# A change to a kernel

A Trainium2 kernel in Tile. Each change is traced through the code before it is run; then its result is given, and at the end why.

## The inputs

From the reference program:

~~~python
D_MODEL = 1024
BATCH = 1
SEQ = 512
DEPTH = 1
N_META = 16
GRID_W = 64
NA_WIN_ROWS = 8
NA_WIN_COLS = 16
NA_HEADS = 8
NA_HEAD_DIM = 64
NA_WIDTH = NA_HEADS * NA_HEAD_DIM
GLA_HEADS = 4
GLA_DK = 64
GLA_DV = 128
GLA_KW = GLA_HEADS * GLA_DK
GLA_VW = GLA_HEADS * GLA_DV
GLA_GATE_RANK = 16
GLA_GATE_TAU = 16.0
GLA_CHUNK = 64
MIX_WIDTH = NA_WIDTH + GLA_VW
IN_COLS = 3 * NA_WIDTH + 2 * GLA_KW + 2 * GLA_VW + 2 * GLA_GATE_RANK
D_FF = 2816
CONV_W = 3
RMS_EPS = 1e-6
HEAD_DIM = 64
ATTN_Q_HEADS = D_MODEL // (2 * HEAD_DIM)
ATTN_KV_HEADS = ATTN_Q_HEADS // 4
ATTN_GROUP = ATTN_Q_HEADS // ATTN_KV_HEADS
ATTN_WIDTH = ATTN_Q_HEADS * HEAD_DIM
KV_WIDTH = ATTN_KV_HEADS * HEAD_DIM
WINDOW = 128
BLOCK = 128
ROPE_THETA = 500000.0
ROT_DIM = HEAD_DIM // 4
RWKV_HEADS = D_MODEL // (2 * HEAD_DIM)
RWKV_WIDTH = RWKV_HEADS * HEAD_DIM
DECAY_RANK = 64
ICLR_RANK = 64
GATE_RANK = 128
N_BRANCH = 2
D_FF_2 = 4 * D_MODEL
PLE_DIM = 256
NORM_EPS = 1e-6
GN_EPS = 64e-5
O_Q = 0
def setup_inputs(seed=0):
    out = dict(first_inputs(seed))
    for name, value in second_inputs(seed + 1).items():
        if name != "x":
            out[name + "_2"] = value
    return out
def setup_inputs(seed=0):
    import zlib
    import numpy as np
    out = dict(_drawn_inputs(seed))
    spreads = {}
    factors = {'ffn_conv_b': 3.225,
     'norm_mix_2': 3.439,
     'q_norm_2': 8.0,
     'k_norm_2': 8.0,
     'sink_2': 8.0,
     'w2_2': 6.412,
     'k_k_2': 38.4,
     'k_a_2': 4.629,
     'lnx_w_2': 43.816,
     'lnx_b_2': 64.0,
     'norm_ple_2': 200.0,
     'norm_ffn_2': 8.0,
     'p_2': 6.623,
     'w_ple_gate_2': 8.0,
     'w_ple_2': 6.61}
    for name, (base, spread) in spreads.items():
        noise = np.random.default_rng([zlib.crc32(name.encode()), seed]).standard_normal(out[name].shape)
        drawn = base * np.exp(spread * noise) if base else spread * noise
        out[name] = __import__('jax').numpy.asarray(drawn.astype(out[name].dtype))
    for name, factor in factors.items():
        out[name] = (out[name] * factor).astype(out[name].dtype)
    return out
~~~

## The kernel

This version passes the check below. Parts that the changes do not touch are left out, as marked.

~~~python
from contextlib import ExitStack
import numpy as np
import concourse.bass as bass
import concourse.tile as tile
from concourse import mybir
F32 = mybir.dt.float32
F32R = mybir.dt.float32r
AF = mybir.ActivationFunctionType
ALU = mybir.AluOpType
AX = mybir.AxisListType
PSUM = bass.MemoryType.PSUM
DRAM = bass.MemoryType.DRAM
D = 1024
S = 512
NM = 16
T = NM + S
DFF = 2816
OFF = 12
TF = T - OFF
# ... lines 20 to 28 left out
        for ks, kc in kchunks:
# ... lines 30 to 63 left out
_SRC = {"w_qkv_2": "w_in_2"}
def _pack_w(w, groups, kchunks, rows=None):
    if rows is not None:
        w = w[rows]
    parts = []
    for cols in groups:
        wc = w[:, cols]
        for ks, kc in kchunks:
            b = wc[128 * ks:128 * (ks + kc)].reshape(kc, 128, len(cols))
            parts.append(np.ascontiguousarray(b.transpose(1, 0, 2)).ravel())
    return np.concatenate(parts)
# ... lines 75 to 81 stand in the diff
    _VOFF[_n] = _o
    _o += _c
NV = _o
def _consts():
    f = np.float32
    i = np.arange(128)
    same = (i[:, None] // 64) == (i[None, :] // 64)
    le = (i[:, None] <= i[None, :])
    ge = (i[:, None] >= i[None, :])
    c = {}
    c["ident"] = np.eye(128, dtype=f)
# ... lines 93 to 96 left out
    na = np.zeros((3, 128, 272), f)
# ... lines 98 to 100 left out
    for t, (q0, w0) in enumerate(((0, 0), (16, 8), (48, 32))):
        cq, ck = q0 + ci[:, None], w0 + j[None, :]
        cs = np.clip(cq - 8, 0, 48)
        na[t, :, :256] = np.where((ck >= cs) & (ck < cs + 16), 0.0, BIG)
    c["namask"] = na.transpose(1, 0, 2).reshape(128, 816)
    i6 = np.arange(64)
    for n, rv in (("rmask_f", False), ("rmask_b", True)):
        tok = 63 - i6 if rv else i6
        before = (lambda s_, t_: s_[:, None] > t_[None, :]) if rv else (lambda s_, t_: s_[:, None] < t_[None, :])
# ... lines 110 to 123 left out
_COFF, _NC = {}, [0, 0]
# ... lines 125 to 129 left out
class Ker:
    def __init__(self, tc, ins, dump=None):
        self.tc, self.nc, self.ins = tc, tc.nc, ins
        self.es = ExitStack()
        self.dump = dump or (lambda *a: None)
    def pool(self, name, bufs=1, space=None, es=None):
        kw = {} if space is None else {"space": space}
        return (es or self.es).enter_context(self.tc.tile_pool(name=name, bufs=bufs, **kw))
    def setup(self):
# ... lines 139 to 146 left out
        self.eps = self.cp.tile([128, 1], F32, name="eps")
# ... lines 148 to 152 left out
        self.ident = self.c("ident")
# ... lines 154 to 156 left out
    def v(self, n, i=0):
        o = _VOFF[n] + i
        return self.vec[:, o:o + 1]
# ... lines 160 to 164 left out
    def split(self, hi, lo, src, gain=None, eng=None):
        nc = self.nc
        if gain is None:
            a = nc.scalar.activation(hi, src, AF.Copy)
            v = (eng or nc.vector).tensor_tensor(lo, src, hi, ALU.subtract)
            return [a, v]
        else:
            nc.scalar.activation(hi, src, AF.Copy, scale=gain)
            nc.vector.scalar_tensor_tensor(lo, src, gain, hi, ALU.mult, ALU.subtract)
# ... lines 174 to 180 left out
    def gemm(self, name, hi, lo, splits, cb, pp, rng=None, krng=None, nb=2, each=False, tag="g", late=0):
# ... lines 182 to 196 left out
        for gi in (rng if rng is not None else range(len(plan))):
# ... lines 198 to 202 left out
            if each:
                ps = [pp.tile([128, 512], F32, tag="g", name=f"ps_{name}_{gi}_{s0}") for s0, s1 in splits]
            else:
                pw = pp.tile([128, len(splits), 512], F32, tag=tag, name=f"ps_{name}_{gi}", bufs=nb)
                ps = [pw[:, si] for si in range(len(splits))]
            for off, ks, kc in chunks:
                wh, wl = self.wload(name, off, kc, ncol)
                for k in range(kc):
                    kk = ks + k - k0
                    for pi, (a, b) in enumerate(((wh, hi), (wh, lo), (wl, hi))):
                        bk = b[kk // 4][:, kk % 4] if isinstance(b, tuple) else b[:, kk]
                        for si, (s0, s1) in enumerate(splits):
                            mm = nc.tensor.matmul(
                                ps[si][:ncol, :s1 - s0], a[:, k, :], bk[:, s0:s1],
                                start=(ks == k0 and k == 0 and pi == 0),
                                stop=(ks + k == kend - 1 and pi == 2))
            self.marks.append(self.last + [mm])
            cb(gi, ps if each else pw)
    def part(self, name, gi, ci, ps, hi, lo, s0, s1, first):
        nc = self.nc
        ncol, chunks = _PLANS[name][0][gi]
        off, ks, kc = chunks[ci]
        wh, wl = self.wload(name, off, kc, ncol)
        for k in range(kc):
            kk = ks + k
            for n, (a, b) in enumerate(((wh, hi), (wh, lo), (wl, hi))):
                nc.tensor.matmul(ps[:ncol, :s1 - s0], a[:, k, :], b[kk // 4][:, kk % 4, s0:s1],
                                 start=first and k == 0 and n == 0, stop=not first and k == kc - 1 and n == 2)
    def gemm_outer(self, name, hi, lo, splits, cb, pp, rng):
        nc = self.nc
        plan = _PLANS[name][0]
        for gi in rng:
            ncol, chunks = plan[gi]
            ws = [self.wload(name, off, kc, ncol) + [ks] for off, ks, kc in chunks]
            kn = sum(c[2] for c in chunks)
            for si, (s0, s1) in enumerate(splits):
                ps = pp.tile([128, 512], F32, tag="g", name=f"ps_{name}_{gi}_{si}")
                n = 0
                for wh, wl, ks in ws:
                    for k in range(wh.shape[1]):
                        kk = ks + k
                        for a, b in ((wh, hi), (wh, lo), (wl, hi)):
                            bk = b[kk // 4][:, kk % 4] if isinstance(b, tuple) else b[:, kk]
# ... lines 246 to 252 stand in the diff
            r = pool.tile([128, n], F32, tag="rs_r", name=name + "_r", bufs=1)
        nb = -(-n // 128)
        while n % nb or (n > 512 and nb % 2):
            nb += 1
        bs = n // nb
        ps = pp.tile([128, 512], F32, tag="s", name=f"{name}_ps")
        for i in range(nb):
            for j, a in enumerate(accs):
# ... lines 261 to 267 stand in the diff
            ps = pp.tile([128, 512], F32, tag="s", name=f"{name}_pr{a}")
            for i in range(step):
                nc.tensor.matmul(ps[:, bs * i:bs * i + bs], rc[:, a + i:a + i + 1].to_broadcast([bs, 128]), self.ident[:bs, :bs],
                                 start=True, stop=True)
            nc.scalar.activation(r[:, bs * a:bs * (a + step)], ps[:, :bs * step], AF.Copy)
        return r
    def block1(self, emit):
        nc, tc, ins = self.nc, self.tc, self.ins
        ap, cp = self.ap, self.cp
        ident = self.ident
        es0 = ExitStack()
# ... lines 279 to 281 left out
        pn_ = self.pool("pn", 3, PSUM, esp)
        ps_ = self.pool("ps", 2, PSUM, esp)
# ... lines 284 to 286 left out
        x0T = ins["x0T"]
        u_hi, u_lo = self.act8("u")
        acc = [n0.tile([128, T], F32, name=f"acc0{i}") for i in range(2)]
        rs = nrm.tile([128, T], F32, tag="rs_r", name="rs0")
        rsq = nrm.tile([128, T], F32, tag="rs_acc", name="rsq")
        splits = [(0, 272), (272, 528)]
        def load_x(k):
            xk = n0.tile([128, T], F32, tag="xk", name=f"xk{k}", bufs=3)
            nc.sync.dma_start(xk, x0T[:, k, :])
            self.split(u_hi[k // 4][:, k % 4, :], u_lo[k // 4][:, k % 4, :], xk, self.v("norm_mix_pre", k))
            if k == 0:
                return xk
            if k < 2:
                nc.scalar.activation(acc[k], xk, AF.Square)
            else:
                sq = n0.tile([128, T], F32, tag="rs_sq", name=f"sq0_{k}", bufs=2)
                nc.scalar.activation(sq, xk, AF.Square)
                (nc.gpsimd, nc.vector)[k % 2].tensor_tensor(acc[k % 2], acc[k % 2], sq, ALU.add)
        first = (0, 1, 3)
        pf = [[pl.tile([128, 512], F32, tag=tg, name=f"ps_first{g}_{i}") for i, (pl, tg) in enumerate(((pg, "g"), (pn_, "n")))] for g in first]
        for h in range(2):
# ... lines 308 to 315 left out
            for k in range(4 * h, 4 * h + 4):
                if k > 0:
                    load_x(k)
                for (ncol, wh, wl), pp in zip(ws, pf):
                    for n, (a, b) in enumerate(((wh, u_hi), (wh, u_lo), (wl, u_hi))):
                        for (s0, s1), p in zip(splits, pp):
                            nc.tensor.matmul(p[:ncol, :s1 - s0], a[:, k % 4, :], b[h][:, k % 4, s0:s1], start=(k == 0 and n == 0), stop=(k == 7 and n == 2))
            if h == 0:
                nc.sync.dma_start(self.cst[0], ins["cst"])
        self.cst.append(nrm.tile([128, _NC[1]], F32, name="cst1"))
        nc.sync.dma_start(self.cst[1], ins["cst1"])
        self.rstd_fin(acc, T, None, ps_, "rs0", rs)
        nc.scalar.activation(rsq, rs, AF.Copy, scale=-0.125)
# ... lines 329 to 331 left out
        na = self.pool("na", 2, None, es2)
        ON = na.tile([128, 4, 512], F32, name="ON", bufs=1)
        es1 = ExitStack()
        gl = self.pool("gla", 1, None, es1)
        zT = gl.tile([33, T], F32, name="zT")
        nc.gpsimd.memset(zT[32:33, :], 1.0)
        up = gl.tile([33, 512], F32, name="up")
        nc.sync.dma_start(up, ins["gla_up"])
        qg, kg = {}, {}
        Vg = gl.tile([128, 4, 512], F32, name="Vg")
        Vgm = gl.tile([16, 512], F32, name="Vgm")
        sg = gl.tile([128, 4, T], F32, name="sg")
        ggh = gl.tile([128, 1], F32, name="ggh")
        nc.vector.tensor_scalar(ggh, self.v("gla_out_gain"), 0.5, None, ALU.mult)
        cur = {}
        def cb_gla(gi, si, ps):
            s0, s1 = splits[si]
            n = s1 - s0
            gi, j = (gi + 1) // 2, (gi + 1) % 2
            f = 2 * (gi - 3) + j if gi < 5 else 2 * (gi - 5) + j
            if gi == 0:
                nc.vector.tensor_tensor(zT[:32, s0:s1], ps[:32, :n], rs[:32, s0:s1], ALU.mult)
            elif gi == 1:
                if si == 0:
                    qg[j] = gl.tile([128, T], F32, tag="qg", name=f"qg{j}")
                nc.vector.scalar_tensor_tensor(qg[j][:, s0:s1], ps[:, :n], 0.125, rs[:, s0:s1], ALU.mult, ALU.mult)
            elif gi == 2:
                if si == 0:
                    kg[j] = gl.tile([128, T], F32, tag="kg", name=f"kg{j}")
# ... lines 361 to 367 stand in the diff
                    pt = pg.tile([128, 4, 128], F32, tag="g", name=f"pvt{f}")
                    for i in range(4):
                        nc.tensor.transpose(pt[:, i, :], vT[:, 16 + 128 * i:144 + 128 * i], ident)
                    nc.scalar.activation(Vg[:, :, 128 * f:128 * f + 128], pt, AF.Copy)
                    pm = pg.tile([128, 512], F32, tag="g", name=f"pvm{f}")
                    nc.tensor.transpose(pm[:16, :128], vT[:, 0:16], ident)
# ... lines 374 to 380 stand in the diff
                nc.vector.scalar_tensor_tensor(sg[:, f, s0:s1], sg[:, f, s0:s1], 1.0, gT[:, s0:s1], ALU.add, ALU.mult)
        tri = [self.c("tri_f"), self.c("tri_b")]
        gm = self.c("gmask").rearrange("p (d t) -> p d t", d=2)
        TT = [(128, 16 + 128 * i) for i in range(4)] + [(16, 0)]
        upv = up.rearrange("p (d h) -> p d h", d=2)
        def gla(p):
            las = []
            for i, (m, o) in enumerate(TT):
                px = ps_.tile([128, 512], F32, tag="s", name=f"pla{p}{i}")
                pxv = px[:m, :256].rearrange("p (d h) -> p d h", d=2)
                nc.tensor.matmul(pxv, zT[:, o:o + m], upv[:, :, 128 * p:128 * p + 128], start=True, stop=True)
                la = gl.tile([128, 256], F32, tag="SS", name=f"la{p}{i}", bufs=9)
                t1 = gl.tile([128, 256], F32, tag="KEt", name=f"lat{p}{i}", bufs=5)
                nc.scalar.activation(t1[:m], px[:m, :256], AF.Abs)
                nc.vector.tensor_scalar(la[:m], px[:m, :256], 0.0, None, ALU.min)
                las.append((la, t1))
            for (la, t1), (m, o) in zip(las, TT):
                last = nc.scalar.activation(t1[:m], t1[:m], AF.Exp, scale=-1.0)
            with tc.issue_after(last.ins):
                for (la, t1), (m, o) in zip(las, TT):
                    nc.scalar.activation(t1[:m], t1[:m], AF.Ln, bias=1.0)
            for (la, t1), (m, o) in zip(las, TT):
                nc.vector.tensor_tensor(la[:m], la[:m], t1[:m], ALU.subtract)
            las = [x[0] for x in las]
            QS = [gl.tile([128, T], F32, tag=f"QS{h}", name=f"QS{p}{h}") for h in range(2)]
            KI = [gl.tile([128, T], F32, tag=f"KI{h}", name=f"KI{p}{h}") for h in range(2)]
            KE = [gl.tile([128, T], F32, tag=f"KE{h}", name=f"KE{p}{h}") for h in range(2)]
            DEC = gl.tile([128, 2, 9], F32, tag="DEC", name=f"DEC{p}")
            for d in range(2):
                pb = ps_.tile([128, 512], F32, tag="s", name=f"pb{p}{d}")
                pbm = ps_.tile([128, 512], F32, tag="s", name=f"pbm{p}{d}")
                cs = slice(128 * d, 128 * d + 128)
# ... lines 413 to 420 stand in the diff
                nc.scalar.activation(iE[:, :16], pbm[:, :16], AF.Exp, scale=-1.0 / 16)
# ... lines 422 to 431 stand in the diff
            KEt = []
            for i, (m, o) in enumerate(TT):
                pt = ps_.tile([128, 2, 128], F32, tag="s", name=f"pke{p}{i}")
                for d in range(2):
                    nc.tensor.transpose(pt[:m, d, :], KE[d][:, o:o + m], ident)
                t = gl.tile([128, 2, 128], F32, tag="KEt", name=f"KEt{p}{i}", bufs=5)
                nc.scalar.activation(t[:m], pt[:m], AF.Copy)
                KEt.append(t)
            SS = [gl.tile([128, 2, 128], F32, tag="SS", name=f"SS{p}{c}", bufs=9) for c in range(9)]
            nc.gpsimd.memset(SS[0][:, 0, :], 0.0)
            nc.gpsimd.memset(SS[8][:, 1, :], 0.0)
            hh = [slice(64 * e, 64 * e + 64) for e in range(2)]
            vcs = [slice(256 * p + 128 * e, 256 * p + 128 * e + 128) for e in range(2)]
            for i in range(8):
                for d, c in ((0, i), (1, 8 - i)):
                    if d == 0 or i == 0:
                        pd = ps_.tile([128, 2, 128], F32, tag="s", name=f"pds{p}{i}{d}")
# ... lines 449 to 456 left out
                    nc.vector.scalar_tensor_tensor(SS[cn][:, d, :], SS[c][:, d, :], DEC[:, d, c:c + 1], pd[:, d, :], ALU.mult, ALU.add)
            ssq = gl.tile([128, 5, 2], F32, tag="gss", name=f"gss{p}")
            nc.gpsimd.memset(ssq, 1.0)
            ons = []
            for i, (m, o) in enumerate(TT):
                on = gl.tile([128, 2, 128], F32, tag="KEt", name=f"gon{p}{i}", bufs=5)
                for e in range(2):
                    am = gl.tile([128, 2, 128], F32, tag="am", name=f"am{p}{i}{e}", bufs=2)
                    at = gl.tile([128, 128], F32, tag="at", name=f"at{p}{i}{e}", bufs=4)
                    pa = ps_.tile([128, 2, 128], F32, tag="s", name=f"pa{p}{i}{e}")
                    for d in range(2):
                        nc.tensor.matmul(pa[:m, d, :m], KI[d][hh[e], o:o + m], QS[d][hh[e], o:o + m], start=True, stop=True)
                    nc.vector.tensor_tensor(am[:m, :, :m], pa[:m, :, :m], gm[:m, :, :m], ALU.mult)
                    nc.vector.tensor_tensor(at[:m, :m], am[:m, 0, :m], am[:m, 1, :m], ALU.add)
                    po = ps_.tile([128, 128], F32, tag="s", name=f"po{p}{i}{e}")
                    V = Vg[:, i, vcs[e]] if i < 4 else Vgm[:, vcs[e]]
                    nc.tensor.matmul(po[:m], at[:m, :m], V, start=True, stop=False)
                    for cc in range(2 if i < 4 else 1):
                        r, c = (hh[cc], 1 + 2 * i + cc) if i < 4 else (slice(0, 16), 0)
                        n = min(m, 64)
                        for d in range(2):
                            nc.tensor.matmul(po[r], QS[d][hh[e], o + n * cc:o + n * cc + n], SS[c][hh[e], d, :], start=False, stop=d == 1)
                    nc.scalar.activation(on[:m, e, :], po[:m], AF.Square, accum_out=ssq[:m, i, e:e + 1])
                    nc.vector.tensor_copy(on[:m, e, :], po[:m])
                ons.append(on)
            nc.scalar.activation(ssq, ssq, AF.Sqrt, bias=self.eps, scale=1.0 / 128)
            nc.vector.reciprocal(ssq, ssq)
            cur["on"] = ons, ssq
        def gla_out(p):
            HP = slice(2 * p, 2 * p + 2)
            ons, ssq = cur["on"]
            for i, (m, o) in enumerate(TT):
                on = ons[i]
                nc.vector.tensor_tensor(on[:m], on[:m], ssq[:m, i].rearrange("p (h o) -> p h o", o=1).to_broadcast([m, 2, 128]), ALU.mult)
                pt = ps_.tile([128, 2, 128], F32, tag="s", name=f"pot{p}{i}")
                for e in range(2):
                    nc.tensor.transpose(pt[:, e, :m], on[:m, e, :], ident[:m, :m])
                y = gl.tile([128, 2, 128], F32, tag="gy", name=f"gy{p}{i}", bufs=1)
                nc.vector.scalar_tensor_tensor(y[:, :, :m], pt[:, :, :m], ggh, sg[:, HP, o:o + m], ALU.mult, ALU.mult)
                self.split(mixg[0][:, HP, o:o + m], mixg[1][:, HP, o:o + m], y[:, :, :m])
# ... lines 497 to 533 stand in the diff
                        pt = pg.tile([128, 4, 128], F32, tag="g", name=f"pvw{p}{hf}")
                        for i in range(4):
                            ct, b = 2 * hf + i // 2, i % 2
# ... lines 537 to 586 stand in the diff
            tc.cur_priority -= n * 1000000
        gemm = lambda cb, *g: self.gemm_outer("w_in", u_hi, u_lo, splits, cb, pg, g)
        triple = lambda p: range(13 + 3 * p, 16 + 3 * p)
        qg[0] = gl.tile([128, T], F32, tag="qg", name="qg0")
        kg[0] = gl.tile([128, T], F32, tag="kg", name="kg0")
        dst = (zT[:32], qg[0], kg[0])
        for i, (s0, s1) in enumerate(splits):
            for t, p in zip(dst, pf):
                o, x = t[:, s0:s1], p[i][:t.shape[0], :s1 - s0]
                (nc.vector.tensor_copy(o, x) if i else nc.scalar.activation(o, x, AF.Copy))
        nc.vector.tensor_tensor(zT[:32], zT[:32], rs[:32], ALU.mult)
        nc.vector.scalar_tensor_tensor(qg[0], qg[0], 0.125, rs, ALU.mult, ALU.mult)
        nc.vector.tensor_tensor(kg[0], kg[0], rs, ALU.mult)
# ... lines 600 to 615 left out
        pl = self.pool("ple", 1, None, es2)
        pp = pl.tile([128, 2, S], F32, name="pp")
        nc.sync.dma_start(pp, ins["pT"])
        p_hi, p_lo = [pl.tile([128, 2, S], F32R, name="p" + x) for x in ("_hi", "_lo")]
        self.split(p_hi, p_lo, pp)
        def cb_p(k, ps):
            t = pl.tile([128, S], F32, tag="pe", name=f"ple{k}", bufs=2)
            nc.scalar.activation(t, ps[0], AF.Copy)
            nc.sync.dma_start(self.pled[k], t)
        tc.cur_priority += 3000000
        self.gemm("w_ple_2", p_hi, p_lo, [(0, S)], cb_p, pg, each=True)
# ... lines 627 to 634 stand in the diff
            psm = ps_.tile([128, 4, 16], F32, tag="s", name=f"psm{e}")
            rr = slice(64 * e, 64 * e + 64)
            for p in range(4):
                nc.tensor.matmul(psm[:16, p, :], QM[rr, p, :], KM[rr, p, :], start=True, stop=True)
            nc.scalar.activation(pmq.rearrange("q (p e) k -> q p e k", e=2)[:, :, e, :], psm[:16], AF.Copy)
        mm_ = na2.tile([16, 8, 1], F32, name="mm_")
        msum = na2.tile([16, 8, 1], F32, name="msum")
        nc.vector.tensor_reduce(mm_, pmq, AX.X, ALU.min)
        nc.vector.tensor_tensor(pmq, pmq, mm_.to_broadcast([16, 8, 16]), ALU.subtract)
        nc.scalar.activation(pmq, pmq, AF.Exp, scale=-1.0)
        nc.vector.tensor_reduce(msum, pmq, AX.X, ALU.add)
        nc.vector.reciprocal(msum, msum)
# ... lines 647 to 679 stand in the diff
            self.dump("mixg_" + nn, mixg[i])
        esp.close()
        pg = self.pool("pgf", 6, PSUM, es0)
        ps_ = self.pool("psf", 2, PSUM, es0)
        fp = self.pool("ffn", 2, None, es0)
        nr2 = self.pool("nr2", 1, None, es0)
        h1 = fp.tile([128, 8, TF], F32, name="h1", bufs=1)
        mx = fp.tile([128, 8, TF], F32, name="mixs", bufs=1)
        HT = TF // 2
        sp1 = [(OFF, OFF + HT), (OFF + HT, T)]
        sp2 = [(0, HT), (HT, TF)]
# ... lines 691 to 694 left out
        fa, fb = self.act4("fa"), [fp.tile([128, 4, T], F32R, name="fb" + x, bufs=1) for x in ("_hi", "_lo")]
        f_hi, f_lo = zip(fa, fb)
        f_hi, f_lo = [tuple(t[:, :, :TF] for t in x) for x in (f_hi, f_lo)]
        def sumsq(acc, x, first, name, late):
            n = x.shape[-1]
            if first:
                nc.scalar.activation(acc, x, AF.Square)
            else:
                sq = nr2.tile([128, T], F32, tag="rs_sq", name="sq_" + name, bufs=2)
                nc.scalar.activation(sq[:, :n], x, AF.Square)
                eng = nc.vector if late else nc.gpsimd
                eng.tensor_tensor(acc, acc, sq[:, :n], ALU.add)
        def mix_half(a):
            s0, s1 = sp2[a]
            def cb(k, ps):
                nc.scalar.activation(mx[:, k, s0:s1], ps[0][:, :HT], AF.Copy)
                sumsq(acc1[:, s0:s1], mx[:, k, s0:s1], k == 0, f"m{k}{a}", True)
            self.gemm("w_o", (mixn[0], mixg[0]), (mixn[1], mixg[1]), [sp1[a]], cb, pg, each=True, late=0 if a else 6)
        def post_half(a):
            s0, s1 = sp2[a]
            self.rstd_fin(acc1[:, s0:s1], HT, nrm, ps_, f"rs1{a}", r1[:, s0:s1])
            for k in range(8):
                xk = nr2.tile([128, T], F32, tag="xk", name=f"xk2_{k}{a}", bufs=2)[:, :HT]
                nc.sync.dma_start(xk, x0T[:, k, OFF + s0:OFF + s1])
                nc.gpsimd.tensor_tensor(mx[:, k, s0:s1], mx[:, k, s0:s1], r1[:, s0:s1], ALU.mult)
                nc.vector.scalar_tensor_tensor(h1[:, k, s0:s1], mx[:, k, s0:s1], self.v("norm_mix_post", k), xk, ALU.mult, ALU.add)
# ... lines 721 to 732 left out
        st = {}
# ... lines 734 to 736 left out
        def cb_ffn(gi, ps, halves=sp2):
# ... lines 738 to 764 left out
        H = S // 2
# ... lines 766 to 786 left out
    def block2_pre(self):
# ... lines 788 to 793 left out
        self.rs = self.cp.tile([128, S], F32, name="rsh")
# ... lines 795 to 815 left out
    def front(self, pg, ps_):
        nc = self.nc
        H = S // 2
# ... lines 819 to 842 left out
    def block2(self, out):
        nc, tc, ins = self.nc, self.tc, self.ins
        ident, v, c = self.ident, self.v, self.c
        es0 = ExitStack()
        pg = self.pool("pg2", 2, PSUM, es0)
        ps_ = self.pool("ps2", 2, PSUM, es0)
# ... lines 849 to 855 left out
        rs = self.rs
# ... lines 857 to 863 left out
        WA = rk.tile([128, S], F32, name="WA")
        GL = self.hacc
# ... lines 866 to 876 left out
        both = ((nc.scalar.activation, (AF.Copy,)), (nc.vector.tensor_copy, ()))
        ev = lambda e, o, i: both[e][0](o, i, *both[e][1])
        H = [slice(64 * e, 64 * e + 64) for e in range(2)]
# ... lines 880 to 882 left out
        R, Kt, V, gate = {}, {}, {}, {}
# ... lines 884 to 891 left out
        def shift(gi, z, eng=nc.vector):
            if gi < 2:
                mi, dst = 12 + gi, (WA, GL)[gi]
            else:
                p, j = (gi - 2) // 3, (gi - 2) % 3
                mi = (4 + p, p, 8 + p)[j]
                dct, nm, bf = ((Kt, "zk", 1), (R, "zr", 1), (V, "zv", 2))[j]
                dst = dct[p] = rk.tile([128, S], F32, tag=nm, name=f"{nm}{p}", bufs=bf)
# ... lines 900 to 915 left out
        def prep(p):
            st = {}
# ... lines 918 to 935 left out
            sq = tmp(f"ksq{p}")
# ... lines 937 to 943 left out
            nb = tmp(f"knb{p}")
# ... lines 945 to 952 left out
            for d in range(2):
# ... lines 954 to 967 left out
                iE = rk.tile([128, S], F32, tag="iEr", name=f"iEr{p}{d}", bufs=1)
# ... lines 969 to 988 left out
                for hf in ((0, 1), (1, 0))[d]:
# ... lines 990 to 993 left out
                    for e in range(2):
                        rr = slice(64 * e, 64 * e + 64)
                        pp = ps_.tile([128, 4, 128], F32, tag="s", name=f"pP{p}{d}{hf}{e}")
# ... lines 997 to 1001 left out
                for e in range(2):
                    for b in range(2):
                        r0 = 64 * (1 - e) + 32 * b
# ... lines 1005 to 1031 left out
        def finish(p, st, u, PCs, XH, LF, M, pool=pa_, tag="a"):
# ... lines 1033 to 1039 left out
            for e in range(2):
                for b in range(2):
                    r0 = 64 * (1 - e) + 32 * b
                    nc.sync.dma_start(M[e][r0:r0 + 32, :, :, 32 * b:32 * b + 32].rearrange("p d c t -> p (d c) t"), sv[e, :, b].rearrange("u s t -> s u t"))
            AXt = LF[:, 0:16, :].rearrange("p (d c) t -> p d c t", d=2)
            R = [slice(64 * (1 - e), 64 * (1 - e) + 32) for e in range(2)]
            Q = [slice(64 * (1 - e) + 32, 64 * (1 - e) + 64) for e in range(2)]
# ... lines 1047 to 1064 left out
        def chain(p, st, u, PCs, XH, LF, M):
# ... lines 1066 to 1085 left out
            for s in range(8):
# ... lines 1087 to 1093 left out
                if s > 0:
# ... lines 1095 to 1097 left out
                    w0, w = w, rk.tile([128, 2, 64], F32, tag="w", name=f"w{p}{s}", bufs=2)
# ... lines 1099 to 1128 left out
                    Sn = rk.tile([128, 2, 64], F32, tag="S", name=f"S{p}{s}", bufs=2)
# ... lines 1130 to 1141 left out
            sq = yt.rearrange("p (c v) -> p c v", c=8)
# ... lines 1143 to 1149 left out
            for e in range(2):
                rr = slice(64 * e, 64 * e + 64)
                for a in range(2):
                    nc.vector.tensor_tensor(YT[64 * a:64 * a + 64, :, rr], Yp[rr, a], sp[rr, a].to_broadcast([64, 4, 64]), ALU.mult)
            pt = pc_.tile([128, 4, 128], F32, tag="y", name=f"pyt{p}")
# ... lines 1155 to 1165 left out
        QT = self.ap.tile([128, 4, 512], F32, tag="act4", name="QT", bufs=6)
        KV = self.ap.tile([128, 2112], F32, tag="act4", name="KV", bufs=6)
        KVv = KV[:, :1024].rearrange("p (i c) -> p i c", i=4)
        def qkv():
            for gi, (ncol, chunks) in enumerate(_PLANS["w_qkv_2"][0]):
# ... lines 1171 to 1179 left out
                for i in range(4):
                    if gi < 2:
                        ov = QT[:, i, :].rearrange("p (j g d) -> p g j d", j=4, g=2)[:, gi]
# ... lines 1183 to 1187 left out
        def qknorm():
            cosv = c("cos").rearrange("p (i o d) -> p i o d", i=4, o=1)
            sinv = c("sin").rearrange("p (i o d) -> p i o d", i=4, o=1)
            for i in range(4):
                for nm, X, H, go in (("q", QT[:, i].rearrange("p (h d) -> p h d", h=8), 8, 0),
                                     ("k", KVv[:, i, 0:128].rearrange("p (h d) -> p h d", h=2), 2, 64)):
                    jk = tmp(f"jk{nm}{i}", "ft")
                    jv = jk[:, :64 * H].rearrange("p (h d) -> p h d", h=H)
                    nc.scalar.activation(jv, X, AF.Square)
                    ss = b2.tile([128, H, 1], F32, tag="ss" + nm, name=f"ss{nm}{i}", bufs=2)
# ... lines 1198 to 1211 left out
        def attention(fp):
# ... lines 1213 to 1234 left out
            pTs = [m2[:, 384 * i:384 + 384 * i] for i in range(4)]
            n_ = 0
            for n in range(4):
# ... lines 1238 to 1240 left out
                nm = b2.tile([128, 8], F32, tag="nm", name=f"nm{n}", bufs=2)
                sm = b2.tile([128, 8], F32, tag="asm", name=f"asm{n}", bufs=2)
                for j in range(4):
                    pSs = []
                    for g in range(2):
                        rr = slice(64 * g, 64 * g + 64)
# ... lines 1247 to 1250 left out
                    for g, pS in enumerate(pSs):
                        h, col = 4 * g + j, 2 * j + g
                        s, pT = sn[n_ % 5][:, :128 * nk], pTs[n_ % 4][:, :128 * nk]
# ... lines 1254 to 1260 left out
                        po = pS[:, 384:448]
# ... lines 1262 to 1296 left out
        st = prep(0)
# ... lines 1298 to 1300 left out
        st = prep(1)
# ... lines 1302 to 1304 left out
        st = prep(2)
# ... lines 1306 to 1308 left out
        st = prep(3)
# ... lines 1310 to 1342 left out
        acc = fp.tile([128, S], F32, tag="rs_acc", name="acc4", bufs=1)
# ... lines 1344 to 1351 left out
        def half(hf):
# ... lines 1353 to 1394 left out
        st = {}
# ... lines 1396 to 1400 left out
    def sqacc(self, acc, x, first, pool, name, n=TF):
# ... lines 1402 to 1404 left out
        else:
            sq = pool.tile([128, T], F32, tag="rs_sq", name="sq_" + name, bufs=2)
# ... lines 1407 to 1442 left out
def build(nc, arrays, out):
    ins = {k: nc.dram_tensor(f"in_{k}", a.shape, F32, kind="ExternalInput").ap() for k, a in arrays.items()}
# ... lines 1445 to 1461 left out
~~~

## The check

Each version is built for the chip and then run in the instruction-level simulator with its race detector on. The run must end, and the outputs must be finite and agree with the reference within bounds. A version can fail by a data race, a semaphore race, a deadlock, NaN or inf, wrong values, a read of memory that it has not written, or a refusal by the build. The simulator fills memory that was never written with NaN and refuses most reads of bytes that still belong to an earlier tile. Tile gives a tile its slot at its first write; tiles of one tag take their slots in the order in which the code first writes them, while other ready work may be reordered; a deadlock over slots is found when the kernel is built. The race detector takes semaphore waits and drains, with what follows from them, as order. Queue order serves between TensorE's matmuls and transposes, except in the row-tile case below; on another engine it does not order a compute instruction's write after an earlier compute instruction's read, whatever the distance. It also counts as data races, when nothing orders them, two engines on one PSUM bank and 32-partition quadrant, reads included; two matmuls from different row tiles of one tiling mode into one bank and quadrant; and two Pool instructions in which different Q7 cores both read or both write the same 16 partitions, the cores being counted from each operand's start partition. A wait on an engine's compute instruction covers its earlier compute instructions. Most reads of SBUF or PSUM bytes last written under another tensor's name are refused, padding included.

## Change 1, to the kernel above

~~~diff
--- before.py
+++ after.py
@@ -75,7 +75,7 @@
 _VEC = [("norm_mix_pre", 8), ("gla_out_gain", 1), ("norm_mix_post", 8), ("norm_ffn_pre", 8),
         ("ffn_conv_w", 132), ("ffn_conv_b", 44), ("norm_ffn_post", 8), ("norm_mix_2", 8), ("shift_mu_2", 14),
         ("a0_2", 8), ("k_k_2", 4), ("k_a_2", 4), ("r_k_2", 8), ("lnx_w_2", 4), ("lnx_b_2", 4),
-        ("norm_ffn_2", 8), ("norm_ple_2", 8)]
+        ("norm_ffn_2", 8), ("norm_ple_2", 8), ("na_out_gain", 4)]
 _VOFF = {}
 _o = 0
 for _n, _c in _VEC:
@@ -246,7 +246,7 @@
                             nc.tensor.matmul(ps[:ncol, :s1 - s0], a[:, k, :], bk[:, s0:s1], start=(n == 0), stop=(n == 3 * kn - 1))
                             n += 1
                 cb(gi, si, ps)
-    def rstd_fin(self, acc, n, pool, pp, name, r=None, rc=None):
+    def rstd_fin(self, acc, n, pool, pp, name, r=None, rc=None, scale=1.0):
         nc = self.nc
         accs = acc if isinstance(acc, list) else [acc]
         if r is None:
@@ -261,7 +261,7 @@
                 nc.tensor.matmul(ps[:bs, i:i + 1], a[:, bs * i:bs * i + bs], self.onesd[:, 0:1], start=j == 0, stop=j == len(accs) - 1)
         if rc is None:
             rc = self.cp.tile([128, 8], F32, tag="rc", name=name + "_rc", bufs=1)[:bs, :nb]
-        nc.scalar.activation(rc, ps[:bs, :nb], AF.Sqrt, bias=self.eps[:bs])
+        nc.scalar.activation(rc, ps[:bs, :nb], AF.Sqrt, bias=self.eps[:bs], scale=scale)
         nc.vector.reciprocal(rc, rc)
         step = nb if n <= 512 else nb // 2
         for a in range(0, nb, step):
@@ -361,7 +361,7 @@
                 nc.vector.tensor_tensor(kg[j][:, s0:s1], ps[:, :n], rs[:, s0:s1], ALU.mult)
             elif gi in (3, 4):
                 if si == 0:
-                    cur["v"] = gl.tile([128, T], F32, tag="vT", name=f"vT{f}", bufs=2)
+                    cur["v"] = na.tile([128, 640], F32, tag="st", name=f"vT{f}", bufs=2)
                 vT = cur["v"]
                 nc.vector.tensor_tensor(vT[:, s0:s1], ps[:, :n], rs[:, s0:s1], ALU.mult)
                 if si == 1:
@@ -374,7 +374,7 @@
                     nc.scalar.activation(Vgm[:, 128 * f:128 * f + 128], pm[:16, :128], AF.Copy)
             else:
                 if si == 0:
-                    cur["v"] = gl.tile([128, T], F32, tag="vT", name=f"gT{f}", bufs=2)
+                    cur["v"] = na.tile([128, 640], F32, tag="st", name=f"gT{f}", bufs=2)
                 gT = cur["v"]
                 nc.vector.tensor_tensor(gT[:, s0:s1], ps[:, :n], rs[:, s0:s1], ALU.mult)
                 nc.scalar.activation(sg[:, f, s0:s1], gT[:, s0:s1], AF.Tanh, scale=0.5)
@@ -413,8 +413,7 @@
                 for i in range(4):
                     nc.tensor.matmul(pb[:, 128 * i:128 * i + 128], las[i][:, cs], tri[d], start=True, stop=True)
                 nc.tensor.matmul(pbm[:, :16], las[4][:16, cs], tri[d][:16, :16], start=True, stop=True)
-                E = gl.tile([128, T], F32, tag="E", name=f"E{p}{d}")
-                iE = gl.tile([128, T], F32, tag="iE", name=f"iE{p}{d}")
+                E, iE = QS[d], KI[d]
                 nc.scalar.activation(E[:, 16:], pb, AF.Exp, scale=1.0 / 16)
                 nc.scalar.activation(E[:, :16], pbm[:, :16], AF.Exp, scale=1.0 / 16)
                 nc.scalar.activation(iE[:, 16:], pb, AF.Exp, scale=-1.0 / 16)
@@ -422,10 +421,10 @@
                 Ex = E[:, 16:].rearrange("p (c t) -> p c t", t=64)
                 last = 63 if d == 0 else 0
                 mlast = 15 if d == 0 else 0
-                nc.vector.tensor_tensor(QS[d], qg[p], E, ALU.mult)
-                nc.vector.tensor_tensor(KI[d], kg[p], iE, ALU.mult)
                 nc.scalar.activation(DEC[:, d, 1:9], Ex[:, :, last], AF.Copy)
                 nc.scalar.activation(DEC[:, d, 0:1], E[:, mlast:mlast + 1], AF.Copy)
+                nc.vector.tensor_tensor(KI[d], kg[p], iE, ALU.mult)
+                nc.vector.tensor_tensor(QS[d], qg[p], E, ALU.mult)
                 kx, ki = [t[d][:, 16:].rearrange("p (c t) -> p c t", t=64) for t in (KE, KI)]
                 nc.vector.tensor_tensor(kx, ki, DEC[:, d, 1:9].rearrange("p (c o) -> p c o", o=1).to_broadcast([128, 8, 64]), ALU.mult)
                 nc.vector.tensor_tensor(KE[d][:, :16], KI[d][:, :16], DEC[:, d, 0:1].to_broadcast([128, 16]), ALU.mult)
@@ -497,37 +496,58 @@
         nm = self.c("namask").rearrange("p (t k) -> p t k", t=3)
         QM = na.tile([128, 4, 16], F32, name="QM", bufs=1)
         KM = na.tile([128, 4, 16], F32, name="KM", bufs=1)
-        VM = [na.tile([16, 128], F32, name=f"VM{p}", bufs=1) for p in range(4)]
-        def window(dst, ps, si, tagm):
-            iv_ = ps[:, 16:272] if si == 0 else ps[:, 0:256]
-            rv_ = rs[:, 16 + 256 * si:272 + 256 * si]
-            for ct, w0 in enumerate((0, 8, 24, 32)):
-                iv, rv = [t.rearrange("p (r c) -> p r c", c=64)[:, :, w0:w0 + 32] for t in (iv_, rv_)]
-                ov = dst[:, ct, 128 * si:128 * si + 128].rearrange("p (r c) -> p r c", c=32)
-                nc.vector.tensor_tensor(ov, iv, rv, ALU.mult)
-            if si == 0:
-                nc.vector.tensor_tensor(tagm, ps[:, 0:16], rs[:, :16], ALU.mult)
-                nc.gpsimd.tensor_copy(dst[:, :, 256:272], tagm.rearrange("p (o k) -> p o k", o=1).to_broadcast([128, 4, 16]))
+        VMz = [na.tile([128, 128], F32, name=f"VMz{p}", bufs=1) for p in range(4)]
+        ptm = na.tile([128, 512], F32, name="PTM", bufs=1)
+        for t in VMz + [ptm]:
+            nc.gpsimd.memset(t, 0.0)
+        own = [slice(0, 64), slice(64, 128)]
+        def stage(dst, ps, si, r):
+            nc.vector.tensor_tensor(dst[:, 256 * si:256 * si + 256], ps[:, 16:272] if si == 0 else ps[:, 0:256], r[:, 16 + 256 * si:272 + 256 * si], ALU.mult)
         def cb_na(gi, si, ps):
             p, j = (gi - 13) // 3, (gi - 13) % 3
+            if si == 0:
+                cur["st"] = na.tile([128, 640], F32, tag="st", name=f"st{p}{j}")
+            st = cur["st"]
             if j == 0:
+                stage(st, ps, si, rsq)
                 if si == 0:
-                    cur["Q"] = na.tile([128, 4, 128], F32, tag="QW", name=f"QW{p}")
                     nc.vector.tensor_tensor(QM[:, p, :], ps[:, 0:16], rsq[:, :16], ALU.mult)
-                iv = (ps[:, 16:272] if si == 0 else ps[:, 0:256]).rearrange("p (r t c) -> p r t c", r=4, t=4)
-                rv = rsq[:, 16 + 256 * si:272 + 256 * si].rearrange("p (r t c) -> p r t c", r=4, t=4)
-                base = cur["Q"][:, 0, 127 - 64 * si:128 - 64 * si]
-                ov = bass.AP(base.tensor, base.offset, [list(base.ap[0]), [-16, 4], [128, 4], [-1, 16]])
-                nc.vector.tensor_tensor(ov, iv, rv, ALU.mult)
+                else:
+                    def tiles(e):
+                        b = st[own[e], 463:464]
+                        return bass.AP(b.tensor, b.offset, [list(b.ap[0]), [16, 4], [-64, 8], [-1, 16]])
+                    cur["QS"] = qs = na.tile([128, 2, 4, 128], F32R, tag="QS", name=f"QS{p}", bufs=1)
+                    qv = qs.rearrange("p e t (r c) -> p e t r c", c=16)
+                    for e in range(2):
+                        nc.scalar.activation(qv[own[e], e], tiles(e), AF.Copy)
+                    for e in range(2):
+                        nc.vector.tensor_tensor(qv[own[1 - e], e], tiles(e), qv[own[e], e], ALU.subtract)
             elif j == 1:
+                stage(st[:, 64:576], ps, si, rs)
+                K = st.rearrange("p (r c) -> p r c", c=64)
                 if si == 0:
-                    cur["K"] = na.tile([128, 4, 272], F32, tag="KW", name=f"KW{p}")
-                window(cur["K"], ps, si, KM[:, p, :])
+                    nc.vector.tensor_tensor(KM[:, p, :], ps[:, 0:16], rs[:, :16], ALU.mult)
+                    km = KM[:, p:p + 1, :].to_broadcast([128, 2, 16])
+                    nc.gpsimd.memset(K[:, 0:1, :], 0.0)
+                    nc.gpsimd.memset(K[:, 9:10, :], 0.0)
+                    nc.gpsimd.tensor_copy(K[:, 0, :].rearrange("p (a b) -> p a b", a=2)[:, :, 16:32], km)
+                    nc.gpsimd.tensor_copy(K[:, 9, 8:40].rearrange("p (a b) -> p a b", a=2), km)
+                else:
+                    cur["KS"] = ks = na.tile([128, 2, 2, 640], F32R, tag="KS", name=f"KS{p}", bufs=1)
+                    for e in range(2):
+                        nc.scalar.activation(ks[own[e], e, 0], st[own[e]], AF.Copy)
+                        nc.vector.tensor_copy(ks[own[1 - e], e, 0], st[own[e]])
+                    for e in range(2):
+                        nc.gpsimd.tensor_tensor(ks[own[e], e, 1], st[own[e]], ks[own[e], e, 0], ALU.subtract)
+                        nc.vector.tensor_tensor(ks[own[1 - e], e, 1], st[own[e]], ks[own[e], e, 0], ALU.subtract)
             else:
                 if si == 0:
-                    cur["V"] = na.tile([128, 4, 272], F32, tag="VTW", name=f"VTW{p}", bufs=1)
-                    cur["vm"] = na.tile([128, 16], F32, tag="vtm", name=f"vtm{p}")
-                window(cur["V"], ps, si, cur["vm"])
+                    cur["V"] = na.tile([128, 4, 256], F32, tag="VTW", name=f"VTW{p}", bufs=1)
+                    nc.vector.tensor_tensor(st[:, 512:528], ps[:, 0:16], rs[:, :16], ALU.mult)
+                iv_, rv_ = ps[:, 16:272] if si == 0 else ps[:, 0:256], rs[:, 16 + 256 * si:272 + 256 * si]
+                for ct, w0 in enumerate((0, 8, 24, 32)):
+                    iv, rv = [t.rearrange("p (r c) -> p r c", c=64)[:, :, w0:w0 + 32] for t in (iv_, rv_)]
+                    nc.vector.tensor_tensor(cur["V"][:, ct, 128 * si:128 * si + 128].rearrange("p (r c) -> p r c", c=32), iv, rv, ALU.mult)
                 if si == 1:
                     VW = na.tile([128, 8, 128], F32, tag="VW", name=f"VW{p}")
                     for hf in range(2):
@@ -537,50 +557,58 @@
                             nc.tensor.transpose(pt[:, i, :], cur["V"][:, ct, 128 * b:128 * b + 128], ident)
                         nc.scalar.activation(VW[:, 4 * hf:4 * hf + 4, :], pt, AF.Copy)
                     pm = pg.tile([128, 512], F32, tag="g", name=f"pvwm{p}")
-                    nc.tensor.transpose(pm[:16, :128], cur["vm"], ident)
-                    nc.scalar.activation(VM[p], pm[:16, :128], AF.Copy)
-                    cur[p] = (cur["Q"], cur["K"], VW)
+                    nc.tensor.transpose(pm[:16, :128], st[:, 512:528], ident)
+                    for e in range(2):
+                        nc.scalar.activation(VMz[p][64 * e:64 * e + 16, own[e]], pm[:16, own[e]], AF.Copy)
+                    cur[p] = (cur["QS"], cur["KS"], VW)
         def na_pair(p):
-            QW, KW, VW = cur[p]
+            QS, KS, VW = cur[p]
             sm = na.tile([128, 2, 4], F32, tag="sm", name=f"sm{p}")
             bms = [[], []]
             for t, s in enumerate((15, 7, -1)):
                 for e in range(2):
                     h = 2 * p + e
-                    rt = na.tile([128, 256], F32, tag="rpb", name=f"rpb{h}{t}", bufs=2)
+                    rt = na.tile([128, 256], F32, tag="rpb", name=f"rpb{h}{t}", bufs=1)
                     tb = ins["rpb"][h:h + 1, :]
                     src = bass.AP(tb.tensor, tb.offset + 16 + s - 15, [[32, 8], [1, 16], [1, 256]])
                     nc.sync.dma_start(rt, src)
                     bm = na.tile([128, 272], F32, tag="bm", name=f"bm{h}{t}", bufs=4)
-                    nc.gpsimd.tensor_tensor(bm[:, :256], nm[:, t, :256], rt, ALU.subtract)
-                    nc.gpsimd.memset(bm[:, 256:], 0.0)
+                    g0, m0 = (0, 256) if t == 1 else (16, 0)
+                    nc.gpsimd.tensor_tensor(bm[:, g0:g0 + 256], nm[:, t, :256], rt, ALU.subtract)
+                    nc.gpsimd.memset(bm[:, m0:m0 + 16], 0.0)
                     bms[e].append(bm)
             for ct in range(4):
-                pzs = []
+                r0, g0, m0 = (1, 0, 256) if ct in (1, 2) else (0, 16, 0)
+                w0 = (0, 8, 24, 32)[ct]
+                if ct % 2 == 0:
+                    PT = na.tile([128, 2, 2, 256], F32, tag="pT", name=f"pT{p}{ct}", bufs=1)
                 for e in range(2):
-                    rr = slice(64 * e, 64 * e + 64)
                     pz = pn_.tile([128, 512], F32, tag="n", name=f"pS{p}{ct}{e}")
-                    nc.tensor.matmul(pz[:, :272], QW[rr, ct, :], KW[rr, ct, :], start=True, stop=True)
-                    pzs.append(pz)
-                for e, pz in enumerate(pzs):
+                    for x in range(2):
+                        kv = KS[:, e, x, :].rearrange("p (r c) -> p r c", c=64)[:, r0:r0 + 9, w0:w0 + 32]
+                        nc.tensor.matmul(pz[:, :288].rearrange("p (r c) -> p r c", c=32), QS[:, e, ct, :], kv, start=x == 0, stop=x == 1)
                     s = na.tile([128, 272], F32, tag="s", name=f"s{p}{ct}{e}", bufs=3)
                     mx = na.tile([128, 1], F32, tag="mx", name=f"mx{p}{ct}{e}", bufs=4)
-                    nc.vector.tensor_tensor_reduce(s, pz[:, :272], bms[e][(0, 1, 1, 2)[ct]], 1.0, 1e38, ALU.add, ALU.min, mx)
+                    nc.vector.tensor_tensor_reduce(s, pz[:, g0:g0 + 272], bms[e][(0, 1, 1, 2)[ct]], 1.0, 1e38, ALU.add, ALU.min, mx)
                     nc.scalar.activation(s, s, AF.Exp, bias=mx, scale=-1.0, accum_out=sm[:, e, ct:ct + 1])
                     nc.vector.reciprocal(sm[:, e, ct:ct + 1], sm[:, e, ct:ct + 1])
-                    nc.tensor.transpose(pz[:, 0:128], s[:, 0:128], ident)
-                    nc.tensor.transpose(pz[:, 128:256], s[:, 128:256], ident)
-                    nc.tensor.transpose(pz[:16, 272:400], s[:, 256:272], ident)
-                    pT = na.tile([128, 256], F32, tag="pT", name=f"pTs{p}{ct}{e}", bufs=2)
-                    pTm = na.tile([16, 128], F32, tag="pTm", name=f"pTm{p}{ct}{e}", bufs=2)
-                    nc.vector.tensor_copy(pT, pz[:, :256])
-                    nc.scalar.activation(pTm, pz[:16, 272:400], AF.Copy)
-                    po = pz[:, 400:464]
+                    nc.vector.tensor_scalar(s, s, sm[:, e, ct:ct + 1], None, ALU.mult)
                     for b in range(2):
-                        nc.tensor.matmul(po, pT[:, 128 * b:128 * b + 128], VW[:, 2 * ct + b, 64 * e:64 * e + 64],
-                                         start=(b == 0), stop=False)
-                    nc.tensor.matmul(po, pTm, VM[p][:, 64 * e:64 * e + 64], start=False, stop=True)
-                    nc.scalar.activation(ON[:, ct, 128 * p + 64 * e:128 * p + 64 * e + 64], po, AF.Copy, scale=sm[:, e, ct:ct + 1])
+                        nc.tensor.transpose(pz[:, 128 * b:128 * b + 128], s[:, g0 + 128 * b:g0 + 128 * b + 128], ident)
+                    nc.tensor.transpose(pz[:16, 288:416], s[:, m0:m0 + 16], ident)
+                    nc.vector.tensor_copy(PT[:, e, ct % 2, :], pz[:, :256])
+                    nc.scalar.activation(ptm[64 * e:64 * e + 16, 128 * ct:128 * ct + 128], pz[:16, 288:416], AF.Copy)
+                if ct % 2 == 0:
+                    continue
+                po = pn_.tile([128, 512], F32, tag="n", name=f"po_na{p}{ct}")
+                half = slice(128 * ct - 128, 128 * ct + 128)
+                nc.tensor.matmul(po[:, :256], VMz[p], ptm[:, half], start=True, stop=False)
+                for c in range(2):
+                    for b in range(2):
+                        for e in range(2):
+                            nc.tensor.matmul(po[own[e], 128 * c:128 * c + 128], VW[:, 2 * (ct - 1 + c) + b, own[e]], PT[:, e, c, 128 * b:128 * b + 128],
+                                             start=False, stop=c == 1 and b == 1)
+                nc.scalar.activation(ON[:, p, half], po[:, :256], AF.Copy)
         def low(n, fn, *args):
             tc.cur_priority += n * 1000000
             fn(*args)
@@ -627,8 +655,8 @@
         tc.cur_priority -= 3000000
         mixn = self.act4("mixn")
         na2 = self.pool("na2", 1, None, es2)
-        gr = na2.tile([128, 512], F32, name="na_gain")
-        nc.sync.dma_start(gr, ins["na_gain"].to_broadcast([128, 512]))
+        gr = na2.tile([16, 512], F32, name="na_gain")
+        nc.sync.dma_start(gr, ins["na_gain"].to_broadcast([16, 512]))
         ONm = na2.tile([16, 512], F32, name="ONm")
         pmq = na2.tile([16, 8, 16], F32, name="pmq")
         for e in range(2):
@@ -647,33 +675,39 @@
         ptm = ps_.tile([128, 8, 16], F32, tag="s", name="ptm")
         for h in range(8):
             nc.tensor.transpose(ptm[:16, h, :], pmq[:, h, :], ident[:16, :16])
-        ptms = na2.tile([16, 8, 16], F32, name="ptms")
-        nc.vector.tensor_copy(ptms, ptm[:16])
+        ptms = na2.tile([128, 8, 16], F32, name="ptms")
+        for e in range(2):
+            nc.vector.tensor_copy(ptms[64 * e:64 * e + 16, e:8:2], ptm[:16, e:8:2])
         pom = ps_.tile([128, 8, 64], F32, tag="s", name="pom")
         for h in range(8):
-            nc.tensor.matmul(pom[:16, h, :], ptms[:, h, :], VM[h // 2][:, 64 * (h % 2):64 * (h % 2) + 64], start=True, stop=True)
+            nc.tensor.matmul(pom[:16, h, :], ptms[64 * (h % 2):64 * (h % 2) + 16, h, :], VMz[h // 2][64 * (h % 2):64 * (h % 2) + 16, own[h % 2]], start=True, stop=True)
         nc.vector.tensor_tensor(ONm.rearrange("p (h d) -> p h d", h=8), pom[:16], msum.to_broadcast([16, 8, 64]), ALU.mult)
-        ss = na2.tile([128, 5], F32, name="nss")
-        nc.vector.memset(ss, 1.0)
-        srcs = [(128, ON[:, ct, :]) for ct in range(4)] + [(16, ONm)]
-        for ct, (m, src) in enumerate(srcs):
-            jk = na2.tile([128, 512], F32, tag="nj", name=f"nj{ct}")
-            nc.scalar.activation(jk[:m], src, AF.Square, accum_out=ss[:m, ct:ct + 1])
-        nc.scalar.activation(ss, ss, AF.Sqrt, bias=self.eps, scale=1.0 / 512)
+        rn = na2.tile([128, 512], F32, name="nrs")
+        nacc = na2.tile([128, 512], F32, name="nacc")
+        for p in range(4):
+            sq = na2.tile([128, 512], F32, tag="no2", name=f"nsq{p}", bufs=2) if p else nacc
+            nc.scalar.activation(sq, ON[:, p, :], AF.Square)
+            if p:
+                nc.vector.tensor_tensor(nacc, nacc, sq, ALU.add)
+        self.rstd_fin(nacc, 512, None, ps_, "rsn", rn, scale=2.0)
+        def grid(t):
+            b = t[:, 127:128]
+            return bass.AP(b.tensor, b.offset, [list(b.ap[0]), [-16, 8], [128, 4], [-1, 16]])
+        for p in range(4):
+            o2 = na2.tile([128, 512], F32, tag="no2", name=f"no2{p}", bufs=2)
+            nc.vector.scalar_tensor_tensor(o2, ON[:, p, :], self.v("na_out_gain", p), rn, ALU.mult, ALU.mult)
+            hv, lv = [t[:, p, 16:].rearrange("p (r t c) -> p r t c", r=8, t=4) for t in mixn]
+            self.split(hv, lv, grid(o2))
+        ss = na2.tile([16, 1], F32, name="nss")
+        jk = na2.tile([16, 512], F32, name="nj")
+        nc.scalar.activation(jk, ONm, AF.Square, accum_out=ss)
+        nc.scalar.activation(ss, ss, AF.Sqrt, bias=self.eps[:16], scale=1.0 / 512)
         nc.vector.reciprocal(ss, ss)
-        for ct, (m, src) in enumerate(srcs):
-            o2 = na2.tile([128, 512], F32, tag="no2", name=f"no2{ct}", bufs=2)
-            nc.vector.scalar_tensor_tensor(o2[:m], src, ss[:m, ct:ct + 1], gr[:m], ALU.mult, ALU.mult)
-            pt = ps_.tile([128, 4, 128], F32, tag="s", name=f"pnt{ct}")
-            for f in range(4):
-                nc.tensor.transpose(pt[:, f, :m], o2[:m, 128 * f:128 * f + 128], ident[:m, :m])
-            if ct < 4:
-                base = pt[:, 0, 127:128]
-                iv = bass.AP(base.tensor, base.offset, [list(base.ap[0]), [128, 4], [-16, 8], [-1, 16]])
-                hv, lv = [t[:, :, 16:].rearrange("p f (r c) -> p f r c", c=64)[:, :, :, 16 * ct:16 * ct + 16] for t in mixn]
-            else:
-                iv, hv, lv = pt[:, :, :16], mixn[0][:, :, :16], mixn[1][:, :, :16]
-            self.split(hv, lv, iv)
+        nc.vector.scalar_tensor_tensor(jk, ONm, ss, gr, ALU.mult, ALU.mult)
+        pt = ps_.tile([128, 4, 128], F32, tag="s", name="pnt")
+        for f in range(4):
+            nc.tensor.transpose(pt[:, f, :16], jk[:, 128 * f:128 * f + 128], ident[:16, :16])
+        self.split(mixn[0][:, :, :16], mixn[1][:, :, :16], pt[:, :, :16])
         es2.close()
         for i, nn in ((0, "hi"), (1, "lo")):
             self.dump("mixn_" + nn, mixn[i])
~~~

### Trace

1. The hunks in order.
- `_VEC` gains `na_out_gain` (4 columns of `vec`).
- `rstd_fin` gains `scale`, passed to its Sqrt.
- `vT` and `gT` move to pool `na`, tag `st`, [128, 640].
- In `gla`, `E, iE` alias `QS[d], KI[d]`; the `DEC` copies move ahead of the in-place products.
- `VM` becomes `VMz` [128,128]; `ptm` [128,512] is new; both are zeroed on GpSimd. `cb_na` stages into `st` and builds F32R tiles `QS` and `KS`.
- `na_pair` runs two F32R matmuls per score, normalises `s`, and accumulates `po` in a new tag `n` bank from `VMz`, `VW`, `PT`.
- `gr` shrinks to 16 partitions.
- `ptms` spreads over partitions 0–15 and 64–79; `pom` matmuls read those rows; the NA norm uses `rstd_fin` with `scale=2.0` and `grid`.

2. In-place `E`. Does `QS[d] = qg[p] * E` overwrite `E` before `DEC` reads it? The two `DEC` copies are traced first on ScalarE, and the VectorE write to the same tile follows as a tracked cross-engine dependency. `KI[d]` is read by `kx` after its product. This closes.

3. Tag `st`. `vT` states `bufs=2` and pool `na` has 2 bufs; all three users are [128, 640]. The order of the gemm calls (lines 600 to 615) is left out. Each `st` is consumed inside its own callback at `si == 1`, so two slots give no visible cycle. The SBUF total cannot be formed from the printed lines.

4. Coverage of `st`. For j=0, columns 0–511 are written; `tiles(e)` starts at 463 and spans 463+48 = 511 down to 463−448−15 = 0. For j=1, `stage` fills 64–575, the memsets fill 0–63 and 576–639, so the whole-tile reads into `ks` see written bytes. For j=2, only 512–527 are written and read. No unwritten read here.

5. The split on `QS`/`KS`. For e=0, partitions 0–63 of `qv[:,0]` hold hi and 64–127 hold lo; `ks[:,0,0]` holds K on both halves, `ks[:,0,1]` the remainder on both. The 128-deep contraction over x=0,1 gives (hi+lo)·(Khi+Klo). The subtracts take both SBUF inputs from `own[e]`, so the same-start-partition rule in the Trainium skill, "VectorE: DVE Perf Modes", holds; only the output moves by 64 partitions, as in the printed `YT[64 * a:64 * a + 64, :, rr]` line. `ks[own[1 - e], e, 0]` is rounded by VectorE while the remainder uses ScalarE's rounding; whether the two agree, and whether GpSimd may write F32R, the Trainium skill does not say. The GpSimd subtract has every operand at the same start partition.

6. Score columns. ct=0: r0=0, w0=0, rows 0–8; row 0 has `km` at 16–31, so `pz` columns 16–31 are meta and 32–287 grid; `s = pz[:, 16:288]` matches `bm` for t=0 (m0=0, g0=16). ct=1: r0=1, w0=8; row 9 columns 8–23 are meta, landing at `pz` 256–271, matching t=1. ct=2: w0=24, row 9 columns 24–39 hold the second copy. ct=3: w0=32, row 0 columns 48–63 hold meta at `pz` 16–31. All four agree with `(0, 1, 1, 2)[ct]`.

7. `po` accumulation. The first matmul has `start=True` over 128 partitions × 256 columns; `VMz[p]` is block-diagonal (rows 64e..64e+15, columns `own[e]`), and `ptm` is zero elsewhere. The later eight per `half` have `start=False` and add on set bits. All use K=128 operands from partition 0, so they differ only in column tile; queue order serves. Three tag `n` slots cover `pz` e=0, `pz` e=1 and `po`, and each `pz` is released after its two copies. `ON[:, p, half]` is filled at ct=1 and ct=3.

8. Name reuse. `ptm = ps_.tile(..., name="ptm")` rebinds the Python variable that `na_pair` closes over. The calls to `na_pair` are left out; `ON` is consumed after this point and only lines 600 to 615 precede it as call sites, so the rebinding comes after tracing.

9. `ptms`. `ptms[64e:64e+16, e:8:2]` is written for e=0,1, and head h reads partitions 64·(h%2).. at index h. These are the written bytes.

10. The `pom` matmuls. `pom` is [128, 8, 64] fp32: 512 words, 2048 bytes, one bank. h=0 reads `ptms[0:16, 0, :]` and `VMz[0][0:16, 0:64]`, writing `pom[:16, 0, :]`. h=1 reads `ptms[64:80, 1, :]` and `VMz[0][64:80, 64:128]`, writing `pom[:16, 1, :]`. h=4 is again row 0, h=7 row 64. The Trainium skill, "TensorE: Matmul & The Clock Gate", takes the row position from where the operands start in SBUF, so even heads run on row tile 0 and odd heads on row tile 64, all with K=16, M=16: one tiling mode. Every output lies in partitions 0–15, quadrant 0 of the same bank. Before the change all operands began at partition 0.

11. Is anything ordering h=0 against h=1? The loop holds only the eight matmuls, and their columns are disjoint. Two TensorE instructions on one PSUM tile get queue order only, which does not serve across row tiles of one tiling mode in one bank and quadrant. The `ptms` input of h=1 comes from the second VectorE copy, which does not depend on matmul h=0; both copies read `ptm` and precede the loop. The Trainium skill, "PSUM — Partial Sum Buffer", states that different row tiles cannot use one bank at the same time and that software must synchronise them. The `psm{e}` code just above gives each row tile its own tile; `pom` does not. This is a bank conflict the detector counts.

12. The norm. `rstd_fin` with n=512 gives nb=4, bs=128. `onesd` is defined in lines left out; if it is 1/1024 as for D, `scale=2.0` yields the mean over 512. `grid` starts at 127 and spans 127+384 = 511 down to 127−112−15 = 0, inverting the reversed order of `tiles`: position 127−16r−c holds token row r, column c. The host packing of `na_out_gain` is left out.

13. Weighing. Steps 2 to 9 and 12 close or rest on unprinted lines; a build refusal over space or F32R writes remains possible but is not shown. The conflict in steps 10 and 11 is present on every schedule, since no wait on the earlier matmul lies between adjacent `pom` matmuls of row tiles 0 and 64. The forecast is a data race on the `pom` bank.

Verdict before the run: it fails with a data race (chance of passing: 10 in 100).

### Result

The version failed with a data race.

~~~text
PsumBankConflict: PSUM bank conflict (core 0): PE WRITE(pom_3683) and the earlier PE WRITE(pom_3683) both use PSUM bank 7, partitions 0-31, and nothing orders them: the earlier instruction is PE instruction #1673 and engine PE is only synchronized with PE instructions through #1667. PSUM collision: two Tensor Engine matmuls from different row tiles (stationary operands at SBUF partitions 0 and 64, tiling mode 32x32) write the same PSUM bank quadrant (partitions 0-15 and 0-15) without ordering. The PE array runs different row tiles of one tiling mode concurrently; on trn2 this is NRT error 1004 (PSUM_COLLISION) at 4 or more fp32 columns per matmul and silently wrong sums at 1-2 columns.
Prior Instruction I-3684 :  PE Matmult wait:S[DVE_49]>=441 out=[dt.float32@pom_3683_set:[[512, 16], [1, 64]]] in=[dt.float32@VMz0_406_set:[[128, 16], [1, 64]], dt.float32@ptms_3680_set:[[128, 16], [1, 16]]] start_tensor_calc=True stop_tensor_calc=True tile_size=(32, 32) tile_position=(0, 0) 
Current Instruction I-3685 :  PE Matmult wait:S[DVE_49]>=442 out=[dt.float32@pom_3683_set+64:[[512, 16], [1, 64]]] in=[dt.float32@VMz0_406_set+8256:[[128, 16], [1, 64]], dt.float32@ptms_3680_set+8208:[[128, 16], [1, 16]]] start_tensor_calc=True stop_tensor_calc=True tile_size=(32, 32) tile_position=(64, 0) 
~~~

## Trying a fix

Steps 10 and 11 found it. `tile_position=(0, 0)` and `(64, 0)` are heads 0 and 1, both writing `pom` in bank 7, partitions 0-31; the earlier is PE #1673, and engine PE is only synchronized through #1667. The repair gives each row tile its own PSUM tile.

~~~diff
--- before.py
+++ after.py
@@ -679,8 +679,10 @@
         for e in range(2):
             nc.vector.tensor_copy(ptms[64 * e:64 * e + 16, e:8:2], ptm[:16, e:8:2])
-        pom = ps_.tile([128, 8, 64], F32, tag="s", name="pom")
-        for h in range(8):
-            nc.tensor.matmul(pom[:16, h, :], ptms[64 * (h % 2):64 * (h % 2) + 16, h, :], VMz[h // 2][64 * (h % 2):64 * (h % 2) + 16, own[h % 2]], start=True, stop=True)
-        nc.vector.tensor_tensor(ONm.rearrange("p (h d) -> p h d", h=8), pom[:16], msum.to_broadcast([16, 8, 64]), ALU.mult)
+        ONmv = ONm.rearrange("p (h d) -> p h d", h=8)
+        for e in range(2):
+            pom = ps_.tile([128, 4, 64], F32, tag="s", name=f"pom{e}")
+            for p in range(4):
+                nc.tensor.matmul(pom[:16, p, :], ptms[64 * e:64 * e + 16, 2 * p + e, :], VMz[p][64 * e:64 * e + 16, own[e]], start=True, stop=True)
+            nc.vector.tensor_tensor(ONmv[:, e:8:2], pom[:16], msum[:, e:8:2].to_broadcast([16, 4, 64]), ALU.mult)
         rn = na2.tile([128, 512], F32, name="nrs")
         nacc = na2.tile([128, 512], F32, name="nacc")
~~~

Each `pom{e}` receives matmuls of one row tile only. Tag `s` has two slots: while both tiles live they lie in different banks, and reuse of a slot waits for its VectorE read. `ptm` is free after its two copies, so no slot cycle appears. The two strided products cover all eight heads of `ONm`. SBUF use is unchanged. The remaining risk is a fault hidden behind the first, such as the GpSimd subtracts that start at partition 64, or the F32R rounding. Chance of passing: 72 in 100.

The patched version passed the check.

The run confirms that separate `pom{e}` tiles remove the bank conflict and that no further fault fails the check; the patched version was not run on a chip. The patch cures the fault. It gives up no part of the change; one product into `ONm` becomes two, and a tag `s` slot used again waits for its earlier reader. No other printed place needs mending.

## Why change 1 failed

The deciding rule is that queue order does not serve between matmuls of different row tiles of one tiling mode that write one bank and quadrant. The check states it, and the Trainium skill, "PSUM — Partial Sum Buffer", agrees. Before the change every operand of these matmuls began at partition 0, so all ran in one row tile and queue order served. By that page a chip raises error 1004 at 4 or more columns per matmul, and these write 64 (not run).

The trace in hindsight. The forecast of a data race was right, and steps 10 and 11 decided it. The patched version passed with only the `pom` lines changed. In the check this settles the doubts left open: the SBUF total in step 3, the F32R writes and rounding in step 5, and, within the check's bounds, `onesd` with the packing of `na_out_gain` in step 12. Steps 3, 8 and 12 rested on left-out lines; step 8 inferred the call sites of `na_pair`.

To carry over. When a change moves some matmul operands to another SBUF start partition with K below 128, list the row tile and the output bank and quadrant of each neighbouring matmul. Matmuls of different row tiles of one tiling mode that write one bank and quadrant conflict when nothing orders them; separate PSUM tiles cure it, as does starting their operands on one row tile, or a wait or an explicit drain between them.
